# A change to a kernel

A Trainium2 kernel in raw Bass. Each change is traced through the code before it is run; then its result is given, and at the end why.

## The inputs

From the reference program:

~~~python
D_MODEL = 1024
BATCH = 1
SEQ = 256
DEPTH = 1
CHUNK = 64
PLE_DIM = 256
BRANCH_WIDTH = D_MODEL // 2
N_BRANCH = 4
SG_BLOCK = 128
SG_GROUPS = 4
SG_WIDTH = BRANCH_WIDTH
GLA_HEADS = 4
GLA_DK = 64
GLA_DV = BRANCH_WIDTH // GLA_HEADS
GLA_RANK = 16
GLA_TAU = 16.0
ATT_HEADS = 8
ATT_HD = BRANCH_WIDTH // ATT_HEADS
ATT_BAND = 9
MAX_REL = 256
REL_TABLE = CHUNK + MAX_REL
CONV_WIDTH = BRANCH_WIDTH
CONV_K = 31
D_FF = 4 * D_MODEL
EPS = 1e-6
NEG_INF = -1e30
IN_SPLITS = (SG_WIDTH, SG_WIDTH,
             GLA_HEADS * GLA_DK, GLA_HEADS * GLA_DK, GLA_HEADS * GLA_DV, GLA_HEADS * GLA_DV, GLA_RANK,
             ATT_HEADS * ATT_HD, ATT_HEADS * ATT_HD, ATT_HEADS * ATT_HD,
             CONV_WIDTH, CONV_WIDTH)
IN_COLS = 2 * SG_WIDTH + 2 * GLA_HEADS * GLA_DK + 2 * GLA_HEADS * GLA_DV + GLA_RANK + 3 * ATT_HEADS * ATT_HD + 2 * CONV_WIDTH
M_HEADS = 4
M_HEAD_DIM = 128
M_WIDTH = M_HEADS * M_HEAD_DIM
M_CONV = 4
M_CHUNK = 64
A_HEADS = 8
A_HEAD_DIM = 64
N_MOD = 6
def setup_inputs(seed=0):
    out = dict(first_inputs(seed))
    for name, value in second_inputs(seed + 1).items():
        if name != "x":
            out[name + "_2"] = value
    return out
def setup_inputs(seed=0):
    import zlib
    import numpy as np
    out = dict(_drawn_inputs(seed))
    spreads = {}
    factors = {'sg_ln_g': 4.262,
     'sg_ln_b': 8.0,
     'gla_b_a': 4.42,
     'gla_norm_g': 3.788,
     'conv_dw_b': 4.11,
     'conv_ln_g': 3.356,
     'conv_ln_b': 8.0,
     'b_gate': 8.0,
     'norm3_g': 8.0,
     'b_ple_gate': 8.0,
     'ada_b_2': 2.75,
     'norm1_g_2': 8.0,
     'norm2_g_2': 8.0,
     'normf_g_2': 26.611,
     'conv_b_2': 175.21,
     'm_norm_g_2': 31.552}
    for name, (base, spread) in spreads.items():
        noise = np.random.default_rng([zlib.crc32(name.encode()), seed]).standard_normal(out[name].shape)
        drawn = base * np.exp(spread * noise) if base else spread * noise
        out[name] = jnp.asarray(drawn.astype(out[name].dtype))
    for name, factor in factors.items():
        out[name] = (out[name] * factor).astype(out[name].dtype)
    return out
~~~

## The kernel

This version passes the check below. Parts that the changes do not touch are left out, as marked.

~~~python
from contextlib import ExitStack
import numpy as np
import concourse.bass as bass
from concourse import mybir
F32 = mybir.dt.float32
F32R = mybir.dt.float32r
I32 = mybir.dt.int32
ALU = mybir.AluOpType
ACT = mybir.ActivationFunctionType
AXX = mybir.AxisListType.X
D = 1024
T = 256
KD = 8
# ... lines 14 to 64 left out
NAMES = (["v", "gv", "ga", "gk", "cg", "ca", "u", "gq", "gr", "aq", "ak", "av",
          "gt0", "br0", "gt1", "br1", "gt2", "br2", "gt3", "br3", "wo", "ff1", "ff2", "ple", "pg",
          "mq0", "mq1", "mif", "mva", "mvb", "aqk", "av2", "mo", "gab", "pm", "pa", "wo2"]
         + [f"{a}{j}" for j in range(NF2 // 2) for a in ("zg", "zu")] + ["dn", "dy", "dz"])
# ... lines 69 to 71 left out
AFTER_VECTOR = ("br3", "wo", "ff2", "pa", "wo2", "dn", "dy", "dz") + tuple(f"zu{j}" for j in range(1, NF2 // 2))
ASIDE = {("gv", 1): 4, ("mva", 1): 4, ("zu1", 0): 6}
BESIDE = {"gk": (8, 16), "mva": (179, 8)}
def main_banks():
    out, n = {}, 0
    for name, (kind, w, lead, c0, m, K) in zip(NAMES, plan()):
        if name in ("ga", "mif"):
            continue
# ... lines 80 to 95 left out
    off, at = {}, 0
# ... lines 97 to 184 left out
TOK = (slice(0, 128), slice(128, 256))
XTILES = (slice(0, 1), slice(1, 4), slice(4, 8))
TAPS = [3] * 13 + [4] * 2 + [5] * 3 + [3, 2] + [1] * 10 + [2] * 7 + [3] * 11
class Signal:
    def __init__(self, h):
        self.h, self.n, self.value, self.fixed = h, 0, {}, False
    def up(self, *name, by=1):
        self.n += by
        for each in (name if isinstance(name[0], tuple) else (name,)):
            self.value[each] = self.n
        return self.h, by
    def at(self, *name):
        return self.h, self.value[name] if self.fixed else 0
# ... lines 198 to 201 left out
        self.engine, self.seen = engine, {}
    def wait_ge(self, h, value):
        if self.seen.get(h.name, 0) < value:
            self.seen[h.name] = value
            self.engine.wait_ge(h, value)
# ... lines 207 to 211 left out
def build(nc, A, out):
# ... lines 213 to 218 left out
    for name, after in STEPS.items():
# ... lines 220 to 228 left out
    with ctx:
# ... lines 230 to 232 left out
        def signals(names):
            of = [Signal(ctx.enter_context(nc.semaphore(name))) for name in names.split()]
            every.extend(of)
            return of
# ... lines 237 to 244 left out
        H = sb("H", [128, KD, T])
# ... lines 246 to 255 left out
        rbc, rbc2 = nrm[:, 3 * T:4 * T], nrm[:, 4 * T:5 * T]
        hv = [t512[i][:, j * T:(j + 1) * T] for i in range(2) for j in range(2)]
        banks = [ctx.enter_context(nc.psum_tensor(f"bank{i}", [128, 512], F32)) for i in range(8)]
# ... lines 259 to 351 left out
        a8r1 = sb("a8r1", [128, 2, T], F32, p3r)
        p3r.close()
        a8r = (a8r0, a8r1)
        p3g = ExitStack()
        gab = sb("gab", [128, 16, T], F32, p3g)
        p3g.close()
        p3.close()
        p4 = ExitStack()
        Uhi = sb("Uhi", [128, NF2, T], F32R, p4)
        Ulo = sb("Ulo", [128, NF2, T], F32R, p4)
        sg_ = sb("sg_", [128, 2, 512], F32, p4)
        p4.close()
        def col(name, i=0, p=slice(0, 128)):
            return cols[p, COFF[name] + i:COFF[name] + i + 1]
        def mat(name, n=128):
            return mats[:, MATS[name]:MATS[name] + n]
        ident = mat("I")
        pairv = lambda b: b[:, :].rearrange("p (j t) -> p j t", j=2)
        flat = lambda t, p: t[:, 2 * p:2 * p + 2, :].rearrange("p a t -> p (a t)")
        half = lambda j: slice(j * T, (j + 1) * T)
        TT = ((0, 0, 128), (1, 128, 384))
        pbuf = [(P1[:, 0, :], nrm[:, T:T + 384]), (P1[:, 1, :], nrm[:, T + 384:T + 768])]
        pbuf2 = [(P3[:, 0, 0, :], P3[:, 0, 1, :]), (P3[:, 1, 0, :], P3[:, 1, 1, :])]
        raw_in = signals(" ".join(f"raw{i}" for i in range(NRAW)))
        x_in = signals("x0 x1 x2")
        ar_in = signals("ar0 ar1 ar2 ar3")
        g1_in, cols_in, mats_in, bc1_in, sgw_in, wa2_in, tb_in, c_in, pos_in, pT_in, bc2_in, bg_in, stored = signals(
            "g1 cols_l mats_l bc1_l sgw_l wa2_l tb_l c_l pos_l pT_l bc2_l bg_l stored")
        hi, lo_v, mm, drained_s, drained_v = signals("hi lo_v mm drained_s drained_v")
        sq, added, summed, root, rstd = signals("sq added summed root rstd")
        ones_v, pad_g, sgm_g, tbm_g, mpad_g = signals("ones_v pad_g sgm_g tbm_g mpad_g")
        xh_s, xh_v = signals("xh_s xh_v")
        xa_m, xa_s, xa_v = signals("xa_m xa_s xa_v")
        xb_m, xb_s, xb_v = signals("xb_m xb_s xb_v")
        x4_m, x4_s, x4_v = signals("x4_m x4_s x4_v")
        ga_s, ga_v = signals("gain_s gain_v")
        ah_s, ah_v = signals("ahead_s ahead_v")
        xf_s, xf_v, xu_m, xu_s, xu_v = signals("xf_s xf_v xu_m xu_s xu_v")
        emb_s, emb_v, emb_m = signals("emb_s emb_v emb_m")
        conv_v, conv_s, conv_pe = signals("conv_v conv_s conv_pe")
        sg_v, sg_s, sg_pe = signals("sg_v sg_s sg_pe")
        gla_v, gla_s, gla_pe = signals("gla_v gla_s gla_pe")
        att_v, att_s, att_pe = signals("att_v att_s att_pe")
        att2_v, att2_s, att2_pe = signals("att2_v att2_s att2_pe")
        gate_s, merge_v, merge_s = signals("gate_s merge_v merge_s")
        res_v, trig_v, trig_s = signals("res_v trig_v trig_s")
        ada_v, ada_s, ada_pe, red_v, mod_v, mod_s = signals("ada_v ada_s ada_pe red_v mod_v mod_s")
        r2_v, aw_v, aw_pe, aw_s, rb_v = signals("r2_v aw_v aw_pe aw_s rb_v")
        shift_s, shift_v, mqk_v, mqk_s = signals("shift_s shift_v mqk_v mqk_s")
        fin_v, fin_s, ifg_v, ifg_s, ifg_pe = signals("fin_v fin_s ifg_v ifg_s ifg_pe")
# ... lines 402 to 408 stand in the diff
                return raw_s.rearrange("p (k c) -> p k c", k=8)[:, :, 0:n], to[:, :, T:T + n]
            k = 4 * (s - first - 1)
            return raw_s.rearrange("p (k c) -> p k c", k=4), to[:, k:k + 4, 0:T]
        def beside(s):
            for name, (first, n) in BESIDE.items():
                if first <= s < first + 3:
                    return name
        joined = {"gk": (Ghi, Glo), "mva": (shifted[:, 0, :, :], shifted[:, 1, :, :])}
        def landed(s):
            return raw_in[s % NRAW].at(s)
        def low(s):
            return lo_v.at(s)
        main = {of: banks[n] for of, n in main_banks().items()}
        def drained(name, p):
            return (drained_s if drained_s.has(name, p) else drained_v).at(name, p)
        def sync_program(sp):
            w = Waiting(sp)
            def load_slab(s):
                if s >= NRAW:
                    w.wait_ge(*hi.at(s - NRAW))
                    w.wait_ge(*low(s - NRAW))
                sp.dma_start(raw[:, s % NRAW, :], A["stream"][s]).then_inc(*raw_in[s % NRAW].up(s, by=16))
            def fetch(n):
                if n < NADA:
                    if n >= 4:
                        w.wait_ge(*ada_v.at(n - 4))
                    else:
                        w.wait_ge(*gla_s.at("hi", 3))
                        w.wait_ge(*gla_v.at("lo", 3))
                        w.wait_ge(*gla_pe.at("o", 1))
                    sp.dma_start(arows[:, n % 4, :],
                                 A["ada"][n // 8, 16 * (n % 8):16 * (n % 8) + 16, :].rearrange("i (g c) -> (i g) c", g=8)
                                 ).then_inc(*ar_in[n % 4].up(n, by=16))
            def ada():
                fetch(0)
                fetch(1)
                fetch(2)
                for n in range(NADA):
                    fetch(n + 3)
                    yield
            def rope():
                for n, p in enumerate(ROPE):
                    w.wait_ge(*drained("aqk", p))
                    if n >= 2:
                        w.wait_ge(*rope_v.at("done", ROPE[n - 2]))
                    for q in range(4):
                        to, of = slice(32 * q, 32 * q + 32), slice(32 * (q ^ 1), 32 * (q ^ 1) + 32)
                        sp.dma_start(a8r[n % 2][to, :, :], a8[of, 2 * p:2 * p + 2, :]
                                     ).then_inc(*turn_in[n % 2].up(p, by=16))
                    yield
            tasks = {"ada": ada(), "rope": rope()}
            for q, c in enumerate(XTILES):
                sp.dma_start(H[:, c, :], A["xT"][:, c, :]).then_inc(*x_in[q].up("in", by=16))
                load_slab(q)
            load_slab(3)
            sp.dma_start(cols[:, 8:NCOL], A["cols"][:, 8:NCOL]).then_inc(*cols_in.up("in", by=16))
            load_slab(4)
            load_slab(5)
            sp.dma_start(mats[:, :], A["mats"]).then_inc(*mats_in.up("in", by=16))
            load_slab(6)
            for name in NAMES:
                if name == "gt1":
                    w.wait_ge(*gla_pe.at("o", 1))
                    w.wait_ge(*gla_v.at("lo", 3))
                    at = COFF["c"]
                    for g in range(8):
                        sp.dma_start(csil[g::8, :].rearrange("i (q k) -> i q k", k=8),
                                     A["cols"][:, at:at + 8].rearrange("(q i) k -> i q k", i=16)
                                     ).then_inc(*c_in.up("in", by=16))
                if name == "gq":
                    sp.dma_start(TB[:, :, :], A["TB"]).then_inc(*tb_in.up("in", by=16))
                if name == "ff1":
                    w.wait_ge(*mm.at("wo", 3))
                    sp.dma_start(posi, A["pos"]).then_inc(*pos_in.up("in", by=16))
                    sp.dma_start(pT, A["pT"]).then_inc(*pT_in.up("in", by=16))
                if name == "mq0":
                    w.wait_ge(*mm.at("pg", 3))
                    w.wait_ge(*aw_v.at(3))
                    at = COFF["bmi"]
                    sp.dma_start(bgates[:, :], A["cols"][0:8, at:at + 1].rearrange("c o -> o c").broadcast_to([128, 8]),
                                 allow_slow_non_contiguous=True
                                 ).then_inc(*bg_in.up("in", by=16))
                    sp.dma_start(bc2[:, :], A["bc2"]).then_inc(*bc2_in.up("in", by=16))
                for what, n in EVENTS[name]:
                    if what == "pair":
                        continue
                    for s in ((7, 8) if n == 1 else (n + 7,)):
                        if n >= 1 and n == int(n) and s < NS:
                            load_slab(int(s))
                    for task in sp_steps.get(n, ()):
                        if task in tasks:
                            next(tasks[task], None)
                    if n == 7:
# ... lines 502 to 512 stand in the diff
            def plain(b):
                pe.matmul(banks[b][:, 0:128], ones[:, :], mats[:, 0:128], start=True, stop=True)
            def between():
                for b in BETWEEN.values():
                    plain(b)
                    yield
            def total(tag, b):
                w.wait_ge(*ones_v.at("set"))
                w.wait_ge(*added.at(tag, 3))
                pe.matmul(banks[b][:, 0:T], ones[:, :], acc, start=True, stop=True).then_inc(*summed.up(tag))
            def r1():
                w.wait_ge(*ones_v.at("set"))
                w.wait_ge(*added.at("r1", 4))
                for tt in range(2):
                    i = pe.matmul(banks[5][:, tt:tt + 1], t512[0][:, tt * 128:tt * 128 + 128], ones[:, 0:1],
                                  start=True, stop=True)
                i.then_inc(*summed.up("r1c"))
                pe.matmul(banks[3][:, 0:T], ones[:, :], t512[0][:, 0:T], start=True, stop=True
                          ).then_inc(*summed.up("r1"))
                yield
            def conv():
                w.wait_ge(*att_v.at("lo", 3))
                for n, tag in enumerate(("mean", "var")):
                    w.wait_ge(*conv_v.at("sum", tag))
                    pe.matmul(banks[3][:, 0:T], ones[:, :], scr[:, n * 512:n * 512 + T], start=True, stop=True
                              ).then_inc(*conv_pe.up(tag))
                    yield
            def ga():
                w.wait_ge(*mats_in.at("in"))
                for tt in range(2):
                    w.wait_ge(*ga_s.at("rows", tt))
                    i = pe.transpose(banks[6][0:16, tt * 128:tt * 128 + 128], gat[:, tt, :], ident)
                i.then_inc(*gla_pe.up("ga"))
                yield
            def sg():
                for gp in range(2):
                    b = banks[(4, 7)[gp]]
                    w.wait_ge(*sgm_g.at("set"))
                    w.wait_ge(*sg_v.at("done", 1))
                    w.wait_ge(*drained("gv", 1))
                    for j in range(2):
                        g = 2 * gp + j
                        for n in range(2):
                            i = pe.matmul(b[:, j * 256 + n * 128:j * 256 + n * 128 + 128],
                                          vt[:, n, g * 128:(g + 1) * 128], sgw[:, g, :], start=True, stop=True)
                    i.then_inc(*sg_pe.up(gp))
                    yield
            def gla():
                w.wait_ge(*drained_v.at("ga", 0))
                w.wait_ge(*wa2_in.at("in"))
                for tt in range(2):
                    i = pe.matmul(banks[5][:, tt * 256:(tt + 1) * 256], aT[0:16, tt * 128:(tt + 1) * 128], wa2[:, :],
# ... lines 565 to 581 left out
                for c in range(4):
                    tt, ps = c // 2, slice(64 * (c % 2), 64 * (c % 2) + 64)
# ... lines 584 to 593 left out
                for pr in range(2):
                    for c in range(4):
                        at = slice(pr * 256 + c * 64, pr * 256 + c * 64 + 64)
                        for hf in range(2):
                            hs = slice(64 * hf, 64 * hf + 64)
# ... lines 599 to 610 left out
            def att():
                for hp in range(4):
                    for hf in range(2):
                        hs = slice(64 * hf, 64 * hf + 64)
# ... lines 615 to 626 left out
                    for hf in range(2):
                        b, sp = banks[6 + hf], pbuf[hf][0]
# ... lines 629 to 631 left out
                        for j in range(3):
                            i = pe.transpose(b[:, j * 128:(j + 1) * 128], sp[:, j * 128:(j + 1) * 128], ident)
# ... lines 634 to 678 left out
            def mlstm():
                for hp in range(2):
# ... lines 681 to 706 left out
                    for i in range(2):
                        h, b = 2 * hp + i, banks[3 + i]
                        vs = slice(h * 128, (h + 1) * 128)
# ... lines 710 to 721 left out
            def att2():
                for hp in range(4):
                    w.wait_ge(*rope_v.at("done", hp // 2))
                    w.wait_ge(*rope_v.at("done", 2 + hp // 2))
                    for hf in range(2):
                        hs = slice(64 * hf, 64 * hf + 64)
# ... lines 728 to 734 left out
                    for hf in range(2):
                        b, sp = banks[5 + hf], pbuf2[hf][0]
                        w.wait_ge(*att2_v.at("w", hp, hf))
                        for j in range(3):
                            i = pe.transpose(b[:, j * 128:(j + 1) * 128], sp[:, j * 128:(j + 1) * 128], ident)
# ... lines 740 to 762 left out
            def ready(name, k):
# ... lines 764 to 825 left out
                if name in ("dn", "dy", "dz"):
# ... lines 827 to 847 left out
            def weights(n=1):
# ... lines 849 to 854 left out
                at = slice(o * 128, (o + n) * 128)
# ... lines 856 to 860 left out
            def first_product(name):
# ... lines 862 to 864 left out
                ts = [slice(tt * 128, (tt + 1) * 128) for tt in range(2)]
                for k in range(K):
                    s, o = u // SLAB, u % SLAB
                    at = slice(o * 128, o * 128 + m)
# ... lines 869 to 890 left out
            for name in NAMES[1:]:
                kind, _, _, _, m, K = PLAN[name]
                if name in ("ga", "mif"):
                    u += SLAB
                    tick()
                    continue
                if kind == "T":
                    bs = [bank(name, tt) for tt in range(2)]
                    for k in range(K):
# ... lines 900 to 906 left out
                        for tt in range(2):
                            o, ts, last = bs[tt][:, 0:m], slice(tt * 128, (tt + 1) * 128), k == K - 1
# ... lines 909 to 918 left out
                    continue
# ... lines 920 to 952 left out
                if name == "dz":
                    w.wait_ge(*added.at("r5", 6))
                    for h in range(2):
                        pe.matmul(banks[3 + h][:, 0:1], acc[:, TOK[h]], ones[:, 0:1], start=True, stop=False)
# ... lines 957 to 960 left out
                    for h in range(2):
                        w.wait_ge(*rstd.at("r5", h))
                        pe.matmul(banks[5 + h][:, 0:128], ones[:, :], t512[0][:, TOK[h]], start=True, stop=True
                                  ).then_inc(*spread_pe.up(h))
        def vector_program(v):
# ... lines 966 to 993 left out
            def split_x(gain, rb, m_, s_, v_, hi_, lo_):
                for k in range(10):
                    if k < 8:
                        if k >= 4:
                            w.wait_ge(*v_.at(k - 4))
                        v.scalar_tensor_tensor(out=hv[k % 4], in0=H[:, k, :], scalar=gain(k), in1=rb,
# ... lines 1000 to 1006 left out
            def split_shifted(gain, shift, rb, m_, s_, v_):
                def rest(k):
# ... lines 1009 to 1012 left out
                def scaled(k):
                    if k >= 4:
                        w.wait_ge(*v_.at(k - 4))
                    v.scalar_tensor_tensor(out=hv[k % 4], in0=H[:, k, :], scalar=gain(k), in1=rb,
# ... lines 1017 to 1023 left out
                rest(0)
                rest(1)
                scaled(4)
                rest(2)
                yield
                scaled(5)
                rest(3)
                scaled(6)
                rest(4)
                yield
                scaled(7)
                rest(5)
                yield
                rest(6)
                rest(7)
# ... lines 1039 to 1136 left out
            def gla():
# ... lines 1138 to 1155 left out
                for c in range(4):
# ... lines 1157 to 1161 left out
                    for pr in range(2):
                        for hf in range(2):
                            hs = slice(64 * hf, 64 * hf + 64)
# ... lines 1165 to 1287 left out
            def sums():
                w.wait_ge(*ada_pe.at("turned"))
                by = mod[:, :].rearrange("p (g j) -> p j g", g=8)
                for b, j, n in ((6, 0, 4), (7, 4, 2)):
                    i = v.tensor_reduce(by[:, j:j + n, :], banks[b][:, 0:128 * n].rearrange(
# ... lines 1293 to 1308 left out
            def r2():
# ... lines 1310 to 1317 left out
                v.tensor_tensor(rbc2, rbc, rbc, ALU.mult).then_inc(*r2_v.up("sq"))
                yield
            def xb():
                w.wait_ge(*rb_v.at("rb"))
                yield from split_shifted(lambda k: modg[:, k:k + 1], lambda k: mod[:, k:k + 1], rbc2, xb_m, xb_s, xb_v)
# ... lines 1323 to 1341 left out
            def final():
                w.wait_ge(*rstd.at("A"))
                for k in range(8):
                    v.scalar_tensor_tensor(out=H[:, k, :], in0=H[:, k, :], scalar=col("fg", k), in1=rbc,
# ... lines 1346 to 1507 left out
            def scaled_low(k, g, hi_, lo_, tile=None):
                return v.scalar_tensor_tensor(out=lo_[:, k, 0:T], in0=H[:, k if tile is None else tile, :], scalar=g,
# ... lines 1510 to 1558 left out
            def low_z(q):
                at = slice(2 * (q % 2), 2 * (q % 2) + 2)
# ... lines 1561 to 1567 left out
            def fin_b(p):
# ... lines 1569 to 1572 left out
                for j in range(2):
                    v.tensor_tensor(mpad[:, 2 * p + j, 3:3 + T], bs[j][:, 0:T], rbc2, ALU.mult
# ... lines 1575 to 1587 left out
            def fin_zu():
# ... lines 1589 to 1600 left out
                w.wait_ge(*zg_s.at("g0"))
# ... lines 1602 to 1604 left out
                i.then_inc(*zg_v.up(0))
# ... lines 1606 to 1612 left out
            def after_pair(name, p, b):
                pair = slice(2 * p, 2 * p + 2)
# ... lines 1615 to 1622 left out
                elif name == "wo":
                    w.wait_ge(*mm.at(name, p))
                    v.tensor_tensor(H[:, pair, :], pairv(b), H[:, pair, :], ALU.add).then_inc(*drained_v.up((name, p)))
# ... lines 1626 to 1633 left out
                elif name == "ff2":
                    w.wait_ge(*mm.at(name, p))
                    w.wait_ge(*r2_v.at("sq"))
                    for j in range(2):
                        i = v.tensor_tensor(ftmp[:, half(j)], b[:, half(j)], rbc2, ALU.mult)
                    i.then_inc(*drained_v.up((name, p)))
                    w.wait_ge(*drained_v.at(name, p))
                    v.tensor_tensor(H[:, pair, :], H[:, pair, :], ftmp[:, :].rearrange("p (j t) -> p j t", j=2), ALU.add
# ... lines 1642 to 1644 left out
                elif name == "pg":
# ... lines 1646 to 1651 left out
                    if p == 3:
# ... lines 1653 to 1656 left out
                        for j in range(2):
                            w.wait_ge(*emb_m.at(p, j))
                            v.tensor_tensor(H[:, 6 + j, :], H[:, 6 + j, :], ple[:, 6 + j, :], ALU.add
# ... lines 1660 to 1668 left out
                    v.tensor_tensor(H[:, pair, :], H[:, pair, :], ple[:, pair, :], ALU.add).then_inc(*res_v.up(name, p))
                elif (name, p) == ("mq0", 0):
                    w.wait_ge(*aw_s.at("root"))
                    v.reciprocal(rbc2, std).then_inc(*rb_v.up("rb"))
                elif name in ("mva", "mvb"):
                    w.wait_ge(*mm.at(name, p))
                    w.wait_ge(*bc2_in.at("in"))
                    at = slice(0, T) if name == "mva" else slice(T, 2 * T)
# ... lines 1677 to 1697 left out
                elif name in ("wo2", "dn"):
                    w.wait_ge(*mm.at(name, p))
                    at = 16 if name == "wo2" else 40
                    for j in range(2):
                        k = 2 * p + j
                        i = v.scalar_tensor_tensor(out=H[:, k, :], in0=b[:, half(j)], scalar=mod[:, at + k:at + k + 1],
                                                   in1=H[:, k, :], op0=ALU.mult, op1=ALU.add)
                    i.then_inc(*drained_v.up((name, p)))
                    if name == "wo2":
                        ahead("wo2", p, lambda k: modg[:, 8 + k:9 + k], hi0, lo0)
                        add_squares("r4", p, t512[0])
                    else:
                        add_squares("r5", p, t512[p % 2])
                elif name == "dy":
                    w.wait_ge(*mm.at(name, p))
                    v.scalar_tensor_tensor(out=H[:, 6, :], in0=b[:, 0:T], scalar=mod[:, 46:47], in1=H[:, 6, :],
                                           op0=ALU.mult, op1=ALU.add).then_inc(*drained_v.up((name, p)))
                    w.wait_ge(*sq.at("r5", 6))
                    w.wait_ge(*added.at("r5", 2))
                    v.tensor_tensor(acc, acc, t512[1][:, 0:T], ALU.add).then_inc(*added.up("r5", 6))
                elif name == "dz":
                    w.wait_ge(*mm.at(name, p))
                    for h in range(2):
                        v.scalar_tensor_tensor(out=H[:, 7, TOK[h]], in0=b[:, TOK[h]], scalar=mod[:, 47:48],
                                               in1=H[:, 7, TOK[h]], op0=ALU.mult, op1=ALU.add
                                               ).then_inc(*drained_v.up(name, p, h))
                elif (name, p) == ("zg0", 0):
                    reciprocal("r4", rbc)
                elif name[:2] == "zu" and name != "zu0":
                    j = int(name[2:])
                    w.wait_ge(*mm.at(name, p))
                    w.wait_ge(*drained("zg%d" % j, 0))
                    v.tensor_tensor(sg_[:, j % 2, :], b[:, :], sg_[:, j % 2, :], ALU.mult
                                    ).then_inc(*drained_v.up((name, p)))
                    low_u(j)
            def after(name):
                if name == "ff1":
                    w.wait_ge(*emb_s.at("hi"))
                    v.tensor_tensor(Blo[:, :, :], pT, Bhi[:, :, :].bitcast(F32), ALU.subtract).then_inc(*emb_v.up("lo"))
                if name == "ple":
                    reciprocal("r3", rbc)
                    shift("pg", mod[:, 0:8], hib, lob)
                if name == "pa":
                    shift("wo2", mod[:, 24:32], hi0, lo0)
                if name == "dz":
                    for h in range(2):
                        w.wait_ge(*root.at("r5", h))
                        v.reciprocal(rbc[:, h:h + 1], std[:, h:h + 1]).then_inc(*rstd.up("r5r", h))
                        w.wait_ge(*rstd.at("r5r", h))
                        v.tensor_scalar(t512[0][:, TOK[h]], ident, rbc[:, h:h + 1], None, ALU.mult
                                        ).then_inc(*rstd.up("r5", h))
                    for h in range(2):
                        w.wait_ge(*fg_s.at("dy"))
                        w.wait_ge(*spread_pe.at(h))
# ... lines 1752 to 1757 stand in the diff
                                            ).then_inc(*out_v.up(h, q))
            v.memset(ones[:, :], 1.0).then_inc(*ones_v.up("set"))
            w.wait_ge(*g1_in.at("in"))
            def first_low(k):
                w.wait_ge(*x_in[(k > 0) + (k > 3)].at("in"))
                w.wait_ge(*xh_s.at(k))
                scaled_low(k % 4, col("n1g", k), Yhi[1 + k // 4], Ylo[1 + k // 4], k).then_inc(*xh_v.up(k))
            for q in range(2):
                first_low(q)
                c = slice(q * 512, q * 512 + 512)
                w.wait_ge(*hi.at("half", q))
                v.tensor_tensor(wlo[:, 0, c], raw[:, 0, c], whi[:, 0, c].bitcast(F32), ALU.subtract
                                ).then_inc(*lo_v.up(("half", q), (q - 1,)))
            for s in range(1, 4):
                first_low(2 * s)
                first_low(2 * s + 1)
                low_part(s)
            w.wait_ge(*sq.at("r1", 1))
            v.tensor_tensor(t512[0][:, :], t512[0][:, :], t512[1][:, :], ALU.add).then_inc(*added.up("r1", 1))
            w.wait_ge(*sq.at("r1", 3))
            v.tensor_tensor(scr[:, 0:512], scr[:, 0:512], scr[:, 512:1024], ALU.add).then_inc(*added.up("r1", 2))
            w.wait_ge(*added.at("r1", 2))
            v.tensor_tensor(t512[0][:, :], t512[0][:, :], scr[:, 0:512], ALU.add).then_inc(*added.up("r1", 3))
            w.wait_ge(*added.at("r1", 3))
            v.tensor_tensor(t512[0][:, 0:T], t512[0][:, 0:T], t512[0][:, T:2 * T], ALU.add).then_inc(*added.up("r1", 4))
            for name in NAMES:
                for what, n in EVENTS[name]:
                    if what == "pair":
                        if (name, n) in ENDS and ENDS[name, n] >= 1 and name != "pg" and (name, n) not in (("br3", 3), ("pa", 3)):
                            low_part(ENDS[name, n] + 3)
                        after_pair(name, n, main[name, n])
                        continue
                    if n == int(n) and n >= 1 and n != LATE:
                        low_part(int(n) + 3)
                    for task in v_steps.get(n, ()):
                        if task in tasks:
                            next(tasks[task], None)
                    if n == LATE:
                        low_part(int(n) + 3)
                after(name)
        def scalar_program(a):
            w = Waiting(a)
            highs = set()
            def high_part(s):
                if s >= NS or s in highs:
                    return
                highs.add(s)
                w.wait_ge(*landed(s))
                if s >= NHL:
                    w.wait_ge(*mm.at("slab", s - NHL))
                if name := beside(s):
                    x, y = narrow(name, s, raw[:, s % NRAW, :], joined[name][0])
                    a.activation(y, x, ACT.Copy).then_inc(*hi.up(s))
                    return
                a.activation(whi[:, s % NHL, :], raw[:, s % NRAW, :], ACT.Copy).then_inc(*hi.up(s))
            def square(tag, p, t):
                a.activation(t, H[:, 2 * p:2 * p + 2, :], ACT.Square).then_inc(*sq.up((tag, p)))
# ... lines 1815 to 1818 left out
            def split_x(m_, s_, hi_):
                for k in range(8):
                    w.wait_ge(*m_.at(k))
                    a.activation(hi_(k), hv[k % 4], ACT.Copy).then_inc(*s_.up(k))
# ... lines 1823 to 1845 left out
            def conv():
                w.wait_ge(*conv_pe.at("mean"))
                a.activation(cg[:, 0, :], banks[3][:, 0:T], ACT.Copy, scale=1.0 / 512).then_inc(*conv_s.up("mu"))
# ... lines 1849 to 1856 left out
                for ct in range(4):
# ... lines 1858 to 1861 left out
                    a.activation(Yhi[0][:, ct, :], ypad[:, ct, 0:T], ACT.Copy).then_inc(*conv_s.up("hi", ct))
                    yield
            def sg():
# ... lines 1865 to 1872 left out
                for gp in range(2):
                    w.wait_ge(*sg_v.at("mul", gp))
                    a.activation(flat(Yhi[0], gp), scr[:, gp * 512:(gp + 1) * 512], ACT.Copy
                                 ).then_inc(*sg_s.up("hi", gp))
                    yield
            def gla():
# ... lines 1879 to 1892 left out
                for hf in range(2):
# ... lines 1894 to 1901 left out
                    for pr in range(2):
                        h = 2 * pr + hf
                        w.wait_ge(*gla_v.at("w", h))
                        a.activation(Yhi[2][:, h, :], gr[:, h, :], ACT.Copy).then_inc(*gla_s.up("hi", h))
# ... lines 1906 to 1915 left out
            def turned(hp, bank0, buf, s_, pe_):
                for hf in range(2):
# ... lines 1918 to 1920 left out
                    a.activation(buf[hf][1], banks[bank0 + hf][:, 0:384], ACT.Copy).then_inc(*s_.up("p", hp, hf))
            def att():
                for hp in range(4):
# ... lines 1924 to 1928 left out
                    a.activation(Yhi[1][:, hp, :], banks[3][:, 0:T], ACT.Copy).then_inc(*att_s.up("hi", hp))
                    yield
            def att2():
                for hp in range(4):
# ... lines 1933 to 1942 left out
                    a.activation(Yahi[:, hp, :], t, ACT.Copy).then_inc(*att2_s.up("hi", hp))
                    yield
            def trig():
                for dst, shift, name in ((sinT, 0.0, "sin"), (cosT, float(np.float32(np.pi / 2)), "cos")):
                    w.wait_ge(*trig_v.at("angle", shift))
                    for q in range(4):
                        r = slice(32 * q, 32 * q + 32)
# ... lines 1950 to 1965 left out
            def emb():
                for p in range(4):
# ... lines 1968 to 1971 left out
                    for j in range(2):
                        i = a.activation(araw[:, p % 2, 512 + j * T:512 + (j + 1) * T], H[:, 2 * p + j, :], ACT.Square,
# ... lines 1974 to 2003 left out
            def mlstm():
                for hp in range(2):
# ... lines 2006 to 2014 left out
                    for i in range(2):
                        w.wait_ge(*ml_pe.at("t", hp, i))
                        a.activation(Wt[:, i, :], banks[3 + i][:, 0:384], ACT.Copy).then_inc(*ml_s.up("p", hp, i))
# ... lines 2018 to 2027 left out
                    for i in range(2):
                        h = 2 * hp + i
                        w.wait_ge(*ml_v.at("y", h))
                        a.activation(Ymhi[:, h, :], hsc[:, i, 1, :], ACT.Copy).then_inc(*ml_s.up("hi", h))
# ... lines 2032 to 2053 left out
            def zfin():
# ... lines 2055 to 2058 left out
                i.then_inc(*zg_s.up("g0"))
                yield
                w.wait_ge(*zg_v.at(0))
                a.activation(flat(Uhi, 0), sg_[:, 0, :], ACT.Copy).then_inc(*xu_s.up(0))
# ... lines 2063 to 2066 left out
            def gain(tag, p, of):
                w.wait_ge(*(drained_v if tag == "wo" else res_v).at(tag, p))
                for k in (2 * p, 2 * p + 1):
                    a.activation(Ahi[:, k, :], H[:, k, :], ACT.Copy, scale=col(of, k)).then_inc(*ga_s.up((tag, k)))
            def ahead(tag, p, g, hi_):
# ... lines 2072 to 2074 left out
                for k in (2 * p, 2 * p + 1):
                    if (tag, p) == ("pg", 3):
                        w.wait_ge(*res_v.at(tag, p, k - 6))
                    a.activation(hi_[:, k, 0:T], H[:, k, :], ACT.Copy, scale=g(k)).then_inc(*ah_s.up((tag, k)))
            def shift(tag, src, hi_):
                for c in (T, T + 1):
                    a.activation(hi_[:, :, c], src, ACT.Copy).then_inc(*shift_s.up(tag, c))
# ... lines 2082 to 2097 left out
            def after_pair(name, p, b):
                pair = slice(2 * p, 2 * p + 2)
# ... lines 2100 to 2103 left out
                elif name == "gk":
                    rows(name, p, gk[:, p, :], ACT.Copy)
                elif name == "gv":
                    rows(name, p, gv[:, p, :], ACT.Copy)
                elif name == "gq":
                    copied(name, p, b[:, :], gq[:, :, :], ACT.Copy, scale=0.125)
                elif name == "gr":
                    copied(name, p, b[:, :], gr[:, pair, :], ACT.Silu)
                elif name == "aq":
                    copied(name, p, b[:, :], aq[:, pair, :], ACT.Copy, scale=0.125)
                elif name == "ak":
                    copied(name, p, b[:, :], ak[:, pair, :], ACT.Copy)
                elif name == "av":
                    copied(name, p, b[:, :], av[:, p, :], ACT.Copy)
# ... lines 2118 to 2124 left out
                elif name == "br3":
                    q = slice(2 * (p % 2), 2 * (p % 2) + 2)
                    if p == 3:
                        for j in range(2):
                            w.wait_ge(*merge_v.at(name, p, j))
                            a.activation(Zhi[1][:, 2 + j, :], merged[:, 6 + j, :], ACT.Copy).then_inc(*merge_s.up(p, j))
                        return
                    w.wait_ge(*merge_v.at(name, p))
                    a.activation(Zhi[p // 2][:, q, :], merged[:, pair, :], ACT.Copy).then_inc(*merge_s.up(p))
# ... lines 2134 to 2138 left out
                elif name == "ff1":
# ... lines 2140 to 2148 left out
                    a.activation(flat(Fhi, p), t[:, :], ACT.Copy).then_inc(*xf_s.up(p))
# ... lines 2150 to 2154 left out
                elif name == "ple":
                    w.wait_ge(*emb_v.at("lo"))
                    copied(name, p, b[:, :], ple[:, pair, :], ACT.Copy)
# ... lines 2158 to 2174 left out
                elif name == "av2":
                    copied(name, p, b[:, :], av2[:, p, :], ACT.Copy)
# ... lines 2177 to 2180 left out
                elif name == "pa":
                    w.wait_ge(*merge2_v.at(p))
                    a.activation(Mhi[:, pair, :], mg2[:, pair, :], ACT.Copy).then_inc(*merge2_s.up(p))
# ... lines 2184 to 2198 left out
                elif name[:2] == "zu" and name != "zu0":
                    j = int(name[2:])
                    w.wait_ge(*drained_v.at(name, p))
                    a.activation(flat(Uhi, j), sg_[:, j % 2, :], ACT.Copy).then_inc(*xu_s.up(j))
                elif name == "dn":
                    if p == 0:
                        a.activation(spare, ones[:, 0:1], ACT.Sqrt)
                    if p >= 2:
                        w.wait_ge(*added.at("r5", p - 2))
                    w.wait_ge(*drained_v.at(name, p))
                    square("r5", p, t512[p % 2][:, :])
                    w.wait_ge(*sq.at("r5", p))
                    for k in (2 * p, 2 * p + 1):
                        i = a.activation(H[:, k, :], H[:, k, :], ACT.Copy, scale=col("mfg", k))
                    i.then_inc(*fg_s.up(p))
                elif name == "dy":
                    w.wait_ge(*added.at("r5", 1))
                    w.wait_ge(*drained_v.at(name, p))
                    a.activation(t512[1][:, half(0)], H[:, 6, :], ACT.Square).then_inc(*sq.up("r5", 6))
                    w.wait_ge(*sq.at("r5", 6))
                    a.activation(H[:, 6, :], H[:, 6, :], ACT.Copy, scale=col("mfg", 6)).then_inc(*fg_s.up("dy"))
                elif name == "dz":
                    for h in range(2):
                        w.wait_ge(*drained_v.at(name, p, h))
                        a.activation(t512[1][:, T + 128 * h:T + 128 * h + 128], H[:, 7, TOK[h]], ACT.Square
                                     ).then_inc(*sq.up("r5", 7, h))
            def after(name):
                if name[:2] == "gt":
                    w.wait_ge(*drained_s.at(name, 3))
                    for p in range(2):
                        g = gates[:, 4 * p:4 * p + 4, :]
                        a.activation(g, g, ACT.Sigmoid).then_inc(*gate_s.up(name[2], p))
                if name == "ff1":
                    w.wait_ge(*pT_in.at("in"))
                    a.activation(Bhi[:, :, :], pT, ACT.Copy).then_inc(*emb_s.up("hi"))
                if name == "ple":
                    w.wait_ge(*rstd.at("r2"))
                    square_root("r3", 3)
                    w.wait_ge(*mod_v.at("mod"))
                    shift("pg", mod[:, 0:8], hib)
                if name == "mo":
                    w.wait_ge(*drained_s.at(name, 1))
                    a.activation(mo[:, :, :], mo[:, :, :], ACT.Sigmoid).then_inc(*mo_s.up("mo"))
                if name == "pa":
                    w.wait_ge(*merge2_v.at("lo", 3))
                    shift("wo2", mod[:, 24:32], hi0)
                if name == "dz":
                    for h in range(2):
                        w.wait_ge(*summed.at("r5", h))
                        a.activation(std[:, h:h + 1], banks[3 + h][:, 0:1], ACT.Sqrt, scale=1.0 / D, bias=col("eps")
# ... lines 2249 to 2254 stand in the diff
                             ).then_inc(*xh_s.up(k))
            a.dma_start(cols[:, 0:8], A["cols"][:, 0:8]).then_inc(*g1_in.up("in", by=16))
            w.wait_ge(*ones_v.at("set"))
            a.activation(spare, ones[:, 0:1], ACT.Copy)
            w.wait_ge(*g1_in.at("in"))
            for q in range(2):
                first_high(q)
                c = slice(q * 512, q * 512 + 512)
                w.wait_ge(*landed(0))
                a.activation(whi[:, 0, c], raw[:, 0, c], ACT.Copy).then_inc(*hi.up(("half", q), (q - 1,)))
            for s in range(1, 4):
                first_high(2 * s)
                first_high(2 * s + 1)
                high_part(s)
            for p, t in enumerate((t512[0][:, :], t512[1][:, :], scr[:, 0:512], scr[:, 512:1024])):
                square("r1", p, t)
            for name in NAMES:
                for what, n in EVENTS[name]:
                    if what == "pair":
                        if name in AFTER_VECTOR and (name, n) in ENDS:
                            high_part(ENDS[name, n] + 4)
                        after_pair(name, n, main[name, n])
                        continue
                    if n == int(n):
                        high_part(int(n) + 4)
                    for task in s_steps.get(n, ()):
                        if task in tasks:
                            next(tasks[task], None)
                after(name)
        def gpsimd_program(g):
            w = Waiting(g)
            g.memset(ypad[:, :, 0:30], 0.0).then_inc(*pad_g.up("set"))
            w.wait_ge(*pad_g.at("set"))
            w.wait_ge(*sgw_in.at("in"))
            g.memset(sgw[64:128, :, 0:64], 0.0).then_inc(*sgm_g.up("set"))
            w.wait_ge(*sgm_g.at("set"))
            w.wait_ge(*tb_in.at("in"))
            g.memset(TB[0:64, :, 64:128], NEG).then_inc(*tbm_g.up("first"))
            w.wait_ge(*tbm_g.at("first"))
            g.memset(TB[0:64, :, 320:384], NEG).then_inc(*tbm_g.up("set"))
            w.wait_ge(*tbm_g.at("set"))
# ... lines 2296 to 2301 stand in the diff
            program(Silent())
        for signal in every:
            signal.n, signal.fixed = 0, True
        for program, engine in programs:
            program(engine)
def _cols_of(v):
    v = np.asarray(v).reshape(-1)
    return v.reshape(-1, 128).T
def _arrays(x):
    f = np.float32
    out = {}
    parts = []
    for kind, w, lead, c0, m, k in plan():
        a = np.asarray(x[w])[lead]
        n = m * 128 if kind == "F" else m
        end = LIMIT.get((w, c0), c0 + n)
        a = a[:, c0:end]
        if a.shape[1] < n:
            a = np.concatenate([a, np.zeros((a.shape[0], n - a.shape[1]), f)], axis=1)
        assert a.shape == (128 * k, n), (w, c0, a.shape, k, n)
        if kind == "F":
            j = min(m, 2)
            parts.append(a.reshape(k, 128, m // j, j, 128).transpose(1, 2, 0, 3, 4).reshape(128, -1))
        else:
            parts.append(a.reshape(k, 128, n).transpose(1, 0, 2).reshape(128, -1))
    ns = n_slabs()
    pad = ns * SLAB * 128 - sum(p.shape[1] for p in parts)
    parts.append(np.zeros((128, pad), f))
    s = np.concatenate(parts, axis=1)
    out["stream"] = np.ascontiguousarray(s.reshape(128, ns, SLAB * 128).transpose(1, 0, 2))
    off, n = columns()
    c = np.zeros((128, n), f)
    def put(name, v):
        c[:, off[name]:off[name] + v.shape[1]] = v
    put("n1g", _cols_of(x["norm1_g"]))
    put("n2g", _cols_of(x["norm2_g"]))
    put("n3g", _cols_of(x["norm3_g"]))
    put("fg", _cols_of(x["final_g"]))
    put("m1g", _cols_of(x["norm1_g_2"]))
    put("m2g", _cols_of(x["norm2_g_2"]))
    put("mfg", _cols_of(x["normf_g_2"]))
    put("bgate", _cols_of(x["b_gate"]))
    put("bple", _cols_of(x["b_ple_gate"]))
    put("clg", _cols_of(x["conv_ln_g"]))
    put("clb", _cols_of(x["conv_ln_b"]))
    put("cb", _cols_of(x["conv_dw_b"]))
    put("cw", np.asarray(x["conv_dw_w"])[0].reshape(31, 4, 128).transpose(2, 1, 0).reshape(128, 124))
    put("glag", _cols_of(x["gla_norm_g"]))
    b = np.asarray(x["b_in_2"])[0]
    c[0:8, off["bmi"]] = b[2048:2056]
# ... lines 2352 to 2388 left out
    out["bc1"] = np.ascontiguousarray(np.broadcast_to(bc[None, :], (128, 1792)))
    out["bc2"] = np.ascontiguousarray(np.broadcast_to(b[None, 1024:1536], (128, 512)))
    out["pos"] = np.ascontiguousarray(np.broadcast_to(np.asarray(x["positions_2"]).astype(np.int32), (128, T)))
# ... lines 2392 to 2416 left out
~~~

## The check

Each version is built for the chip and then run in the instruction-level simulator with its race detector on. The run must end, and the outputs must be finite and agree with the reference within bounds. A version can fail by a data race, a semaphore race, a deadlock, NaN or inf, wrong values, a read of memory that it has not written, or a refusal by the build. The simulator fills memory that was never written with NaN and refuses most reads of bytes that still belong to an earlier tile.

## Change 1, to the kernel above

~~~diff
--- before.py
+++ after.py
@@ -402,7 +402,7 @@
         ml_v, ml_s, ml_pe, rope_v = signals("ml_v ml_s ml_pe rope_v")
         turn_in = signals("turn0 turn1")
         mo_s, gab_s, merge2_v, merge2_s = signals("mo_s gab_s merge2_v merge2_s")
-        zg_v, zg_s, fg_s, out_v, spread_pe = signals("zg_v zg_s fg_s out_v spread_pe")
+        zg_v, zg_s, fg_s, out_v, out_g, spread_pe = signals("zg_v zg_s fg_s out_v out_g spread_pe")
         def narrow(name, s, raw_s, to):
             first, n = BESIDE[name]
             if s == first:
@@ -502,11 +502,10 @@
                         sp.dma_start(bc1[:, :], A["bc1"]).then_inc(*bc1_in.up("in", by=16))
                         sp.dma_start(sgw[:, :, :], A["sgw"]).then_inc(*sgw_in.up("in", by=16))
                         sp.dma_start(wa2[:, :], A["wa2"]).then_inc(*wa2_in.up("in", by=16))
-            for h in range(2):
-                for q in range(2):
-                    at = slice(4 * q, 4 * q + 4)
-                    w.wait_ge(*out_v.at(h, q))
-                    sp.dma_start(out[:, at, TOK[h]], H[:, at, TOK[h]]).then_inc(*stored.up(h, q, by=16))
+            for h, q in ((0, 0), (1, 0), (0, 1), (1, 1)):
+                at = slice(4 * q, 4 * q + 4)
+                w.wait_ge(*(out_g.at("rest") if (h, q) == (0, 1) else out_v.at(h, q)))
+                sp.dma_start(out[:, at, TOK[h]], H[:, at, TOK[h]]).then_inc(*stored.up(h, q, by=16))
             w.wait_ge(*stored.at(1, 1))
         def tensor_program(pe):
             w = Waiting(pe)
@@ -1752,6 +1751,8 @@
                         for q in range(2):
                             if q:
                                 w.wait_ge(*fg_s.at("dz"))
+                                if h == 0:
+                                    continue
                             at = slice(4 * q, 4 * q + 4)
                             v.tensor_tensor(H[:, at, TOK[h]], H[:, at, TOK[h]],
                                             banks[5 + h][:, 0:128].unsqueeze(1).broadcast_to([128, 4, 128]), ALU.mult
@@ -2249,6 +2250,8 @@
                                      ).then_inc(*root.up("r5", h))
                     w.wait_ge(*sq.at("r5", 7, 1))
                     a.activation(H[:, 7, :], H[:, 7, :], ACT.Copy, scale=col("mfg", 7)).then_inc(*fg_s.up("dz"))
+                    w.wait_ge(*spread_pe.at(0))
+                    a.activation(rbc2[:, 0:128], banks[5][:, 0:128], ACT.Copy).then_inc(*fg_s.up("spread"))
             def first_high(k):
                 w.wait_ge(*x_in[(k > 0) + (k > 3)].at("in"))
                 a.activation(Yhi[1 + k // 4][:, k % 4, :], H[:, k, :], ACT.Copy, scale=col("n1g", k)
@@ -2296,6 +2299,11 @@
             w.wait_ge(*mm.at("pg", 3))
             w.wait_ge(*aw_v.at(3))
             g.memset(mpad[:, :, 0:3], 0.0).then_inc(*mpad_g.up("set"))
+            w.wait_ge(*fg_s.at("dz"))
+            w.wait_ge(*fg_s.at("spread"))
+            g.tensor_tensor(H[:, 4:8, TOK[0]], H[:, 4:8, TOK[0]],
+                            rbc2[:, 0:128].unsqueeze(1).broadcast_to([128, 4, 128]), ALU.mult
+                            ).then_inc(*out_g.up("rest"))
         programs = ((sync_program, nc.sync), (tensor_program, nc.tensor), (vector_program, nc.vector),
                     (scalar_program, nc.scalar), (gpsimd_program, nc.gpsimd))
         for program, _ in programs:
~~~

### Trace

1. The hunks, in order.
- Hunk 1 adds one semaphore, `out_g`.
- Hunk 2 (sync) reorders the four output stores to (h,q) = (0,0), (1,0), (0,1), (1,1). Store (0,1) now waits on `out_g.at("rest")` in place of `out_v.at(0,1)`. It touches `H[:, at, TOK[h]]`, `out` and `stored`.
- Hunk 3 (vector) skips the multiply for h=0, q=1 and with it the increment `out_v.up(0,1)`. The wait on `fg_s.at("dz")` stays.
- Hunk 4 (scalar) adds, after the "dz" scaling, a wait on `spread_pe.at(0)` and a Copy of `banks[5][:, 0:128]` into `rbc2[:, 0:128]`, which increments `fg_s.up("spread")`.
- Hunk 5 (gpsimd) waits on `fg_s` "dz" and "spread", multiplies `H[:, 4:8, TOK[0]]` by the broadcast `rbc2[:, 0:128]`, and increments `out_g.up("rest")`.

2. Hunk 1. One more semaphore is added to a set of roughly 130 that the printed `signals(...)` lines declare. The Trainium skill, "Trainium Kernel Development and Optimization", gives 256 per core. `signals` registers the new one in `every`, so its value is fixed in the second pass like the others.

3. Counts after hunk 3. `out_v` now goes (0,0)→1, (1,0)→2, (1,1)→3. The sync engine waits for 1, then 2, then `out_g`≥1, then `out_v`≥3. No printed line asks for `out_v.at(0,1)`, so no missing key is looked up. Each value is reached by one increment on one engine. `stored` goes 16, 32, 48, 64 in the new order, and (1,1) is last, so `stored.at(1,1)` = 64, the total of all four stores.

4. Counts of `fg_s`. The "dn" pairs increment it first, then "dy", then "dz", then the new "spread" = "dz"+1. All of these come from the scalar engine and the new one is last, so the earlier values are unchanged. The gpsimd waits at "dz" and "dz"+1 each name a single increment.

5. Can the new waits form a cycle? The chain for h=0 runs as follows. Scalar Sqrt gives `root.up("r5",0)`. The vector `reciprocal` and `tensor_scalar` give `rstd.up("r5",0)`. The tensor matmul into `banks[5 + h][:, 0:128]` gives `spread_pe.up(0)`. The scalar engine issues both Sqrt instructions and the "dz" scaling before `w.wait_ge(*spread_pe.at(0))`, and nothing in that chain needs a later scalar instruction. Gpsimd waits only on scalar, and sync waits on vector and gpsimd. The waits resolve in order.

6. Operands of hunk 5. `H` and `rbc2 = nrm[:, 4*T:5*T]` are used as SBUF tensors throughout, so gpsimd receives no PSUM operand. The shapes are [128,4,128] against a [128,1,128] view broadcast to [128,4,128], which agree. The allocation of `nrm` is left out.

7. Who writes `rbc2[:, 0:128]` before gpsimd reads it? The new scalar Copy does, and gpsimd waits on `fg_s.at("spread")`, attached to that instruction. The printed earlier readers of `rbc2` are vector instructions (ff2, `xb`, `fin_b`). Later vector increments such as `drained_v` for "dz", which the scalar engine waits on in `after_pair("dz")`, come after them on the vector engine. Other users in omitted lines cannot be judged. The value is the same row of reciprocal roots that vector used for h=0, copied in fp32.

8. Writers of `H[:, 4:8, TOK[0]]` before gpsimd. Tiles 4 and 5 are scaled at "dn" p=2, tile 6 at "dy", and tile 7 at "dz". These scalings are all scalar writes whose increments precede or equal `fg_s` "dz", which gpsimd waits on; vector's updates of the same tiles come before them through `drained_v`. The scalar Square reads of tile 7 are closed by `w.wait_ge(*sq.at("r5", 7, 1))` ahead of the "dz" scaling. Vector meanwhile writes `H[:, 0:4, TOK[0]]`, `H[:, 0:4, TOK[1]]` and `H[:, 4:8, TOK[1]]`, which are disjoint from the gpsimd region. The store (0,1) waits on `out_g`. These SBUF accesses are ordered.

9. The new PSUM read of hunk 4. Who else touches bank 5 after `spread_pe.up(0)`? The vector loop, run by hand:
- h=0: wait `fg_s` "dy", wait `spread_pe` ≥1. At q=0 the `tensor_tensor` reads `banks[5][:, 0:128]` broadcast over 4 tiles, 128 partitions, and increments `out_v` to 1. At q=1 it waits on `fg_s` "dz" and hits `continue`.
- h=1: wait `spread_pe` ≥2, then q=0 and q=1 read bank 6.

The scalar sequence is the "dz" scaling, a wait for `spread_pe` ≥1, then the Copy that reads `banks[5][:, 0:128]` on 128 partitions.

10. Is either read of bank 5 ordered after the other? The vector read at (0,0) has waited on `fg_s` only up to "dy". It meets "dz" afterwards and never waits on "spread". Scalar therefore gives vector no edge that covers the Copy. In the other direction, the scalar engine's last waits are `summed` ("r5"), `sq` ("r5",7,1) and `spread_pe.at(0)`. The increment `spread_pe.up(0)` follows `rstd("r5",0)`, which vector raises before its read of bank 5. The scalar engine never waits on `out_v.at(0,0)`. Both instructions are released by the same increment, `spread_pe` = 1, and nothing lies between them.

11. Does a read against a read count? The Trainium skill, "PSUM — Partial Sum Buffer", states that two different engines on one bank and quadrant at once raise `PSUM_COLLISION`. It includes a ScalarE read paired with a VectorE read, and says colliding readers mostly get wrong data. Here both cover all four quadrants of bank 5 and the same 128 columns. Before the change only vector read banks 5 and 6 in this tail. Scalar read only banks 3 and 4, and those reads were ordered ahead through `root`. The change creates an unordered pair of accesses to bank 5 from two engines.

12. The tensor write into bank 5 is closed for both readers by `spread_pe.at(0)`, whose increment is attached to the matmul. The matmul for h=1 goes to bank 6 and does not meet the scalar Copy.

13. Weighing. The semaphore counts agree, no cycle exists, the gpsimd operands are legal, and the SBUF accesses to `H` and `rbc2` are closed by `fg_s` and `out_g`. One fault remains: the scalar Copy of bank 5 and the vector multiply for (0,0) read the same bank and quadrants with no ordering edge. The edge is missing on every schedule, and both instructions start from the same increment. The forecast is that the race detector reports a PSUM bank conflict on bank 5 near the end of the run.

Verdict before the run: it fails with a data race (chance of passing: 12 in 100).

### Result

The version failed with a data race.

~~~text
PsumBankConflict: PSUM bank conflict (core 0): Activation READ(bank5) and the earlier DVE READ(bank5) both use PSUM bank 5, partitions 0-31, and nothing orders them: the earlier instruction is DVE instruction #1158 and engine Activation is only synchronized with DVE instructions through #1155.
Prior Instruction I-11879 : DVE TensorTensor wait:S[spread_pe]>=1 out=[dt.float32@H_set:[[2048, 128], [256, 4], [1, 128]]] in=[dt.float32@H_set:[[2048, 128], [256, 4], [1, 128]], dt.float32@bank5_set:[[512, 128], [0, 4], [1, 128]]] op=AluOpType.mult  update:S[out_v]++1
Current Instruction I-13562 : ACT Activation wait:S[spread_pe]>=1 out=[dt.float32@nrm_set+1024:[[1280, 128], [1, 128]]] in=[dt.float32@bank5_set:[[512, 128], [1, 128]], 0, 1, 0] func=ActivationFunctionType.Copy  update:S[fg_s]++1
~~~

## Trying a fix

Step 10 already found this fault. The message's DVE #1158 is the (0,0) multiply that raises `out_v`; Activation I-13562 is the new Copy that raises `fg_s`. Both wait only for `spread_pe` at 1, and Activation is synchronized with DVE only through #1155. The Copy needs `out_v.at(0, 0)`.

~~~diff
--- before.py
+++ after.py
@@ -2252,4 +2252,5 @@
                     a.activation(H[:, 7, :], H[:, 7, :], ACT.Copy, scale=col("mfg", 7)).then_inc(*fg_s.up("dz"))
                     w.wait_ge(*spread_pe.at(0))
+                    w.wait_ge(*out_v.at(0, 0))
                     a.activation(rbc2[:, 0:128], banks[5][:, 0:128], ACT.Copy).then_inc(*fg_s.up("spread"))
             def first_high(k):
~~~

The new wait names `out_v` at 1, raised by the multiply that reads bank 5, so the Copy follows it. That multiply needs `fg_s` "dy" and `spread_pe` at 1, both reached without the Copy, so no cycle forms. Vector later reads only bank 6, and its further `out_v` increments follow the counted one. Left-out users of bank 5 or `nrm`, and the gpsimd multiply that the first fault hid, remain a small risk. Chance of passing: 93 in 100.

The patched version passed the check.

The pass confirms that one wait on `out_v.at(0, 0)` orders the two reads of bank 5 for the simulator; the patched version was not run on a chip. The patch cures the fault. It gives up the overlap of the Copy with vector's first multiply, so the gpsimd multiply also starts after that one. All of the change is kept, and the printed code shows no other place to mend. The forecast's words on left-out users were a guess.

## Why change 1 failed

The rule is in the Trainium skill, "PSUM — Partial Sum Buffer": two engines on one bank and quadrant at once collide, two reads included. Before the change no printed scalar line read bank 5 in this tail, so `spread_pe` had only to order the matmul against one reader, vector. By that page a chip would be harmed when the reads overlap, with status 1004 and mostly wrong data read.

The trace in hindsight. Steps 9 to 11 decided it, and they hold. The "roughly 130" of step 2 is loose: before the change the printed `signals(...)` lines declare 114 semaphores besides the `NRAW` raw ones, which leaves its conclusion unchanged. Steps 6 and 7 rested partly on left-out lines: the allocation of `nrm`, other users of `rbc2`. The message prints `nrm_set+1024` with 128 fp32 columns, which matches `4 * T`. The patched version keeps the new semaphore, the Copy into `rbc2[:, 0:128]` and the gpsimd multiply as they were, so its pass largely settles those doubts for the build and the simulator.

To carry over. When a change adds a scalar or vector access to a PSUM bank, read or write, list every access that another engine makes to the same bank and quadrant. Waiting on the same producer does not order two readers; one must wait, directly or through a chain of waits, on the other's completion.
